# A change to a kernel

A Trainium2 kernel in raw Bass. Each change is traced through the code before it is run; then its result is given, and at the end why.

## The inputs

From the reference program:

~~~python
D_MODEL = 1024
BATCH = 1
SEQ = 1024
DEPTH = 2
CTX_LEN = 256
GRID_W = 64
F32 = jnp.float32
GLA_HEADS = 4
GLA_DK = 64
GLA_DV = 64
GLA_GATE_RANK = 16
GLA_GATE_NORM = 16.0
GLA_CHUNK = 64
DIFF_HEADS = 4
DIFF_DH = 32
DIFF_DV = 2 * DIFF_DH
SWA_HEADS = 8
SWA_KV_HEADS = 2
SWA_Q_PER_KV = SWA_HEADS // SWA_KV_HEADS
SWA_DH = 64
WINDOW = 128
BLOCK = 128
ROPE_BASE = 10000.0
GLA_QK_W = GLA_HEADS * GLA_DK
GLA_V_W = GLA_HEADS * GLA_DV
DIFF_QK_W = DIFF_HEADS * 2 * DIFF_DH
DIFF_V_W = DIFF_HEADS * DIFF_DV
SWA_Q_W = SWA_HEADS * SWA_DH
SWA_KV_W = SWA_KV_HEADS * SWA_DH
IN_SPLITS = (GLA_QK_W, GLA_QK_W, GLA_V_W, GLA_V_W, GLA_GATE_RANK, GLA_GATE_RANK,
             DIFF_QK_W, DIFF_QK_W, DIFF_V_W, SWA_Q_W, SWA_KV_W, SWA_KV_W)
IN_WIDTH = 2 * GLA_QK_W + 2 * GLA_V_W + 2 * GLA_GATE_RANK + 2 * DIFF_QK_W + DIFF_V_W + SWA_Q_W + 2 * SWA_KV_W
MIX_WIDTH = GLA_V_W + DIFF_V_W + SWA_Q_W
FFN_HIDDEN = ((8 * D_MODEL // 3 + 255) // 256) * 256
def setup_inputs(seed: int = 0) -> dict:
    key = jax.random.key(seed)
    ks = jax.random.split(key, 20)
    D = D_MODEL
    def nrm(k, shape, s):
        return jax.random.normal(k, shape, F32) * s
    return {
        'x': nrm(ks[0], (BATCH, SEQ, D), 1.0),
        'c': nrm(ks[1], (BATCH, D), 1.0),
        'ctx': nrm(ks[2], (BATCH, CTX_LEN, D), 1.0),
        'c_ctx': nrm(ks[3], (D,), 1.0),
        'w_ada': nrm(ks[4], (DEPTH, D, 6 * D), 0.5 * D ** -0.5),
        'b_ada': nrm(ks[5], (DEPTH, 6 * D), 0.02),
        'w_in': nrm(ks[6], (DEPTH, D, IN_WIDTH), D ** -0.5),
        'w_gla_gate': nrm(ks[7], (DEPTH, 2, GLA_GATE_RANK, GLA_QK_W), GLA_GATE_RANK ** -0.5),
        'b_gla_gate': nrm(ks[8], (DEPTH, 2, GLA_QK_W), 0.1),
        'gla_norm_g': 1.0 + nrm(ks[9], (DEPTH, GLA_DV), 0.02),
        'diff_lambda': nrm(ks[10], (DEPTH, 4, DIFF_DH), 0.1),
        'diff_norm_g': 1.0 + nrm(ks[11], (DEPTH, DIFF_DV), 0.02),
        'swa_sink': nrm(ks[12], (DEPTH, SWA_HEADS), 0.5),
        'w_out': nrm(ks[13], (DEPTH, MIX_WIDTH, D), MIX_WIDTH ** -0.5 * DN_BETA),
        'ln_g': 1.0 + nrm(ks[14], (DEPTH, 2, D), 0.02),
        'ln_b': nrm(ks[15], (DEPTH, 2, D), 0.02),
        'w_ffn_gate': nrm(ks[16], (DEPTH, D, FFN_HIDDEN), D ** -0.5),
        'w_ffn_up': nrm(ks[17], (DEPTH, D, FFN_HIDDEN), D ** -0.5),
        'w_ffn_down': nrm(ks[18], (DEPTH, FFN_HIDDEN, D), FFN_HIDDEN ** -0.5 * DN_BETA),
    }
def setup_inputs(seed=0):
    import zlib
    import numpy as np
    out = dict(_drawn_inputs(seed))
    spreads = {}
    factors = {'ctx': 5.035,
     'b_ada': 4.993,
     'w_gla_gate': 7.588,
     'b_gla_gate': 8.0,
     'gla_norm_g': 51.24,
     'diff_lambda': 8.0,
     'diff_norm_g': 44.266,
     'swa_sink': 200.0}
    for name, (base, spread) in spreads.items():
        noise = np.random.default_rng([zlib.crc32(name.encode()), seed]).standard_normal(out[name].shape)
        drawn = base * np.exp(spread * noise) if base else spread * noise
        out[name] = __import__('jax').numpy.asarray(drawn.astype(out[name].dtype))
    for name, factor in factors.items():
        out[name] = (out[name] * factor).astype(out[name].dtype)
    return out
~~~

## The kernel

This version passes the check below. Parts that the changes do not touch are left out, as marked.

~~~python
import math
from contextlib import ExitStack
import concourse.bass as bass
import concourse.mybir as mybir
F32 = mybir.dt.float32
F32R = mybir.dt.float32r
I32 = mybir.dt.int32
ALU = mybir.AluOpType
ACT = mybir.ActivationFunctionType
AX = mybir.AxisListType
P = 128
LAYERS = 2
D = 1024
KT = D // P
N_CTX, N_LAT = 256, 1024
T = N_CTX + N_LAT
CTX_TILES, LAT_TILES = N_CTX // P, N_LAT // P
TILES = CTX_TILES + LAT_TILES
BANK = 512
# ... lines 20 to 42 left out
DIFF_HEADS, DIFF_DH = 4, 32
EARLY_HEADS = 3
SWA_HEADS, SWA_Q_PER_KV, SWA_DH = 8, 4, 64
SWA_KEYS = N_CTX + 3 * P
Q_RING = 4
# ... lines 48 to 62 left out
        self.r, self.units, self.before = r, units, before
# ... lines 64 to 77 left out
def allocators(nc, ctx, phase):
    def sb(name, shape, dt=F32):
        return ctx.enter_context(nc.sbuf_tensor(name, shape, dt))
    def ps(name, shape):
        return ctx.enter_context(nc.psum_tensor(name, shape, F32))
    def sem(name):
        return nc.alloc_semaphore(phase + name)
# ... lines 85 to 89 left out
def projection_weights(nc, ctx, layer, ring=None):
    sb, _, sem = allocators(nc, ctx, f"in_w{layer}_")
# ... lines 92 to 100 left out
    sb, _, sem = allocators(nc, ctx, f"ring{layer}_")
# ... lines 102 to 108 left out
def first_norm(nc, t, res):
    with nc.cleanup_on_exit(), ExitStack() as ctx:
        sb, ps, sem = allocators(nc, ctx, "first_")
        uhi, ulo, ident, silu_c, weights = res["uhi"], res["ulo"], res["ident"], res["silu_c"], res["in_weights"]
# ... lines 113 to 134 left out
        c_in, c_silu, cs_set, b_set, eps_set = sem("c_in"), sem("c_silu"), sem("cs_set"), sem("b_set"), sem("eps_set")
# ... lines 136 to 139 left out
        normed, turned, u_done, hi_done, lo_pool, lo_dve = (
# ... lines 141 to 151 left out
        def modulated(u):
# ... lines 153 to 229 left out
        def _(act):
# ... lines 231 to 233 left out
            def normalize(i):
                act.wait_ge(nm_done, i + 1)
                act.activation(h[:, i, :], h[:, i, :], ACT.Identity, scale=rstd[:, i:i + 1], bias=nmu[:, i:i + 1]).then_inc(normed, 1)
            def deviation(i):
                act.wait_ge(mv_done, i + 1)
                act.activation(sd[:, i:i + 1], mv[:, i, 1:2], ACT.Sqrt, bias=eps[:, 0:1]).then_inc(sd_done, 1)
# ... lines 240 to 260 left out
        def _(dve):
# ... lines 262 to 267 left out
            def normalizers(i):
                dve.wait_ge(sd_done, i + 1)
                dve.reciprocal(rstd[:, i:i + 1], sd[:, i:i + 1]).then_inc(rs_done, 1)
                dve.wait_ge(rs_done, i + 1)
                dve.scalar_tensor_tensor(nmu[:, i:i + 1], mv[:, i, 0:1], -1.0, rstd[:, i:i + 1], ALU.mult, ALU.mult).then_inc(nm_done, 1)
# ... lines 273 to 288 left out
            for u in range(len(units)):
                dve.wait_ge(u_done, u + 1)
                dve.tensor_copy(uhi[:, parts(u), columns(u)], modulated(u)).then_inc(hi_done, 1)
                if low_by_dve(u):
                    dve.wait_ge(hi_done, u + 1)
                    dve.tensor_tensor(ulo[:, parts(u), columns(u)], modulated(u), uhi[:, parts(u), columns(u)].bitcast(F32), ALU.subtract).then_inc(lo_dve, 1)
def norm_tiles(nc, t, res, kind, layer, tiles, last):
    with nc.cleanup_on_exit(), ExitStack() as ctx:
        sb, ps, sem = allocators(nc, ctx, f"norm_{kind}{layer}_")
        nm = f"norm_{kind}{layer}_"
        post = kind != "input"
        attn = kind == "attention"
        modulated = not last
# ... lines 302 to 306 left out
        streams = [0, 1] if tiles[0] == 0 else [1]
        next_mod = {"input": (layer, 0, 1), "attention": (layer, 3, 4), "ffn": (layer + 1, 0, 1)}[kind]
        gate_at = 2 if attn else 5
        ln_at = 0 if attn else 1
        uhi, ulo, ident = res["uhi"], res["ulo"], res["ident"]
# ... lines 312 to 314 left out
        gate = sb(nm + "gate", [P, 2, D]) if post else None
        lng = sb(nm + "lng", [P, D]) if post else None
        lnb = sb(nm + "lnb", [P, D]) if post else None
        shift = sb(nm + "shift", [P, 2, KT])
        scale = sb(nm + "scale", [P, 2, KT])
# ... lines 320 to 325 left out
        if attn:
# ... lines 327 to 330 left out
            Y = ps(nm + "y", [P, 2, D])
# ... lines 332 to 339 left out
            acc = ps(nm + "ada_acc", [P, 2, BANK])
        ada_in = [sem(f"ada_in{s}") for s in range(2)] if post else res["inputs"]["ada_in"]
        bias_in = [sem(f"bias_in{s}") for s in range(2)]
# ... lines 343 to 349 stand in the diff
        gated, summed = sem("gated"), sem("summed")
        st_done, mv_done, sd_done, rs_done, nm_done, normed = (
            [sem(n + str(j)) for j in range(2)] for n in ("st_done", "mv_done", "sd_done", "rs_done", "nm_done", "normed"))
        centered, h_done = sem("centered"), sem("h_done")
# ... lines 354 to 360 stand in the diff
            return i - first_pair + u // 2
        def has_chunk(i, u, live, lag):
            return chunked and live(lag) and (not isinstance(i, int) or i + u // 2 >= first_chunks)
# ... lines 364 to 386 left out
        def first_tile(i, u):
            return isinstance(i, int) and i == first_pair and u == 0
        @block.sync
        def _(sp):
# ... lines 391 to 394 left out
            def step(i, r, live):
# ... lines 396 to 408 left out
                if live(0):
                    s = r % 2
                    if attn and not first_tile(i, r):
                        wait_count(sp, mix_lo, count(i, r) - 1)
                        mixed_columns(sp, i, s)
                    if post or not isinstance(i, int) or count(i, r) > 2:
                        wait_count(sp, summed if post else normed[1], count(i, r) - 2)
                        sp.dma_start(hres[:, s, :], src_rows(i, s)).then_inc(h_in[s], 16)
                if post and live(NEXT) and not late(i, r - NEXT):
                    u = r - NEXT
                    sp.wait_ge(h_done, count(i, u))
# ... lines 420 to 438 left out
        def _(pe):
            def step(i, r, live):
                if attn and live(PROD):
                    u, s = r - PROD, (r - PROD) % 2
                    pe.wait_ge(mix_lo, count(i, u))
                    wait_count(pe, gated, count(i, u) - 2)
# ... lines 445 to 461 left out
                if live(NEXT) and not late(i, r - NEXT):
                    u = r - NEXT
                    s = u % 2
                    pe.wait_ge(normed[1], count(i, u))
                    wait_count(pe, u_done, count(i, u) - 2)
# ... lines 467 to 469 left out
            if modulated:
                stagger(pe, step)
        @block.vector
        def _(dve):
            for j in range(KT // 4, KT // 2):
# ... lines 475 to 482 stand in the diff
                for half in range(2):
                    dve.bn_stats(stats[:, s, j, half, :], src[:, s, half * BANK:(half + 1) * BANK]).then_inc(st_done[j], 1)
                wait_apart(dve, st_done[j], 2 * count(i, u), passed)
                dve.bn_aggr(mv[:, s, j, :], stats[:, s, j, :, :]).then_inc(mv_done[j], 1)
            def inverse(i, u, j):
                s = u % 2
                dve.wait_ge(sd_done[j], count(i, u))
                dve.reciprocal(rstd[:, s, j:j + 1], sd[:, s, j:j + 1]).then_inc(rs_done[j], 1)
                dve.wait_ge(rs_done[j], count(i, u))
            def normalizers(i, u, j):
                s = u % 2
                inverse(i, u, j)
                dve.scalar_tensor_tensor(nmu[:, s, j:j + 1], mv[:, s, j, 0:1], -1.0, rstd[:, s, j:j + 1], ALU.mult, ALU.mult).then_inc(nm_done[j], 1)
            def step(i, r, live):
                if post and live(NEXT) and not late(i, r - NEXT):
                    normalizers(i, r - NEXT, 1)
                if post and live(SUM):
                    u, s = r - SUM, (r - SUM) % 2
                    wait_count(dve, h_out[s], 16 * slot_count(i, u))
                    if modulated:
                        wait_count(dve, normed[1], count(i, u) - 2)
                    if attn:
                        dve.wait_ge(y_done, count(i, u))
# ... lines 506 to 511 stand in the diff
                    dve.scalar_tensor_tensor(h[:, s, :], hres[:, s, :], ALPHA, h[:, s, :], ALU.mult, ALU.add).then_inc(summed, 1)
                    if not late(i, u):
                        dve.wait_ge(summed, count(i, u))
                        statistics(i, u, 0, h)
                        dve.wait_ge(mv_done[0], count(i, u))
                        dve.scalar_tensor_tensor(h[:, s, :], h[:, s, :], mv[:, s, 0, 0:1], lng[:, :], ALU.subtract, ALU.mult).then_inc(centered, 1)
                        inverse(i, u, 0)
                        dve.wait_ge(centered, count(i, u))
# ... lines 520 to 525 stand in the diff
                    statistics(i, u, 1, h)
                if not post and live(SPLIT):
                    u, s = r - SPLIT, (r - SPLIT) % 2
                    dve.wait_ge(u_done, count(i, u))
                    dve.tensor_copy(uhi[:, :, bass.ds(i * 2 * P + u * P, P)], x[:, s, :].rearrange("p (k n) -> p k n", k=KT)).then_inc(u_hi, 1)
                if not post and live(NEXT):
                    normalizers(i, r - NEXT, 1)
# ... lines 533 to 539 left out
            stagger(dve, step)
        @block.scalar
        def _(act):
# ... lines 543 to 550 stand in the diff
                act.activation(sd[:, s, j:j + 1], mv[:, s, j, 1:2], ACT.Sqrt, bias=eps[:, 0:1]).then_inc(sd_done[j], 1)
            def normalize(i, u):
                s = u % 2
                act.wait_ge(nm_done[1], count(i, u))
                wait_count(act, u_lo, count(i, u) - 2)
                act.activation(x[:, s, :], h[:, s, :], ACT.Identity, scale=rstd[:, s, 1:2], bias=nmu[:, s, 1:2]).then_inc(normed[1], 1)
            def step(i, r, live):
                if post and live(NEXT) and not late(i, r - NEXT):
                    normalize(i, r - NEXT)
                if attn and live(0) and not first_tile(i, r):
                    s = r % 2
                    act.wait_ge(mix_in, 16 * count(i, r))
                    wait_count(act, y_done, count(i, r) - 2)
# ... lines 564 to 569 stand in the diff
                                           scale=scale[:, stream(i, u), k:k + 1], bias=shift[:, stream(i, u), k:k + 1])
                    m.then_inc(u_done, 1)
                if post and live(SUM) and not late(i, r - SUM):
                    deviation(i, r - SUM, 0)
                if post and live(SPLIT) and not late(i, r - SPLIT):
                    u, s = r - SPLIT, (r - SPLIT) % 2
                    act.wait_ge(u_done, count(i, u))
                    act.copy(uhi[:, :, bass.ds(i * 2 * P + u * P, P)], x[:, s, :].rearrange("p (k n) -> p k n", k=KT)).then_inc(u_hi, 1)
                if post and live(SUM) and not late(i, r - SUM):
                    deviation(i, r - SUM, 1)
                if not post and live(NEXT):
                    deviation(i, r - NEXT, 1)
                    normalize(i, r - NEXT)
            stagger(act, step)
        @block.gpsimd
# ... lines 585 to 600 stand in the diff
                    pool.wait_ge(mix_hi, count(i, r))
                    pool.tensor_tensor(mlo[:, s, :, :], mix[:, :, :], mhi[:, s, :, :].bitcast(F32), ALU.subtract).then_inc(mix_lo, 1)
                if modulated and live(SPLIT) and not late(i, r - SPLIT):
                    u, s = r - SPLIT, (r - SPLIT) % 2
                    at = bass.ds(i * 2 * P + u * P, P)
                    pool.wait_ge(u_hi, count(i, u))
                    pool.tensor_tensor(ulo[:, :, at], x[:, s, :].rearrange("p (k n) -> p k n", k=KT), uhi[:, :, at].bitcast(F32), ALU.subtract).then_inc(u_lo, 1)
            stagger(pool, step)
def input_projection(nc, t, res, layer, begun, loaded):
    with nc.cleanup_on_exit(), ExitStack() as ctx:
        sb, ps, sem = allocators(nc, ctx, f"in{layer}_")
        nm = f"in{layer}_"
        uhi, ulo, ident = res["uhi"], res["ulo"], res["ident"]
# ... lines 614 to 624 left out
        gate = sb(nm + "gate", [P, 2, BANK])
# ... lines 626 to 737 left out
        def _(pool):
# ... lines 739 to 748 left out
            def split(n):
                s = n % 2
                pool.wait_ge(w_hi, n + 1)
                pool.tensor_tensor(wlo[:, s, :, :], raw[:, s, :].rearrange("p (k n) -> p k n", k=KT),
                                   whi[:, s, :, :].bitcast(F32), ALU.subtract).then_inc(w_ready, 1)
# ... lines 754 to 820 left out
        def _(act):
            def split(n):
                s = n % 2
                act.wait_ge(raw_in[s], n // 2 * 16 + 16)
                if n >= 2:
                    act.wait_ge(chunk_done, number_of_last(n - 2) + 1)
                act.copy(whi[:, s, :, :], raw[:, s, :].rearrange("p (k n) -> p k n", k=KT)).then_inc(w_hi, 1)
# ... lines 828 to 839 left out
            def finish_plain(n):
# ... lines 841 to 845 left out
                if n == LAST:
                    first, last = chunks_of(n)[0], chunks_of(n)[-1]
# ... lines 848 to 982 left out
    sb, _, sem = allocators(nc, ctx, f"early{layer}_")
# ... lines 984 to 1005 left out
def gated_linear_attention(nc, t, res, layer, tiles):
    with nc.cleanup_on_exit(), ExitStack() as ctx:
        sb, ps, sem = allocators(nc, ctx, f"gla{layer}_")
        nm = f"gla{layer}_"
        ident = res["ident"]
        H, STEPS, RING = 4, 5, 3
        NS = H * STEPS
        HALF = P // 2
# ... lines 1014 to 1030 left out
        S = sb(nm + "S", [P, 2, NCH, HALF])
# ... lines 1032 to 1047 left out
        zeroed, eps_set = sem("zeroed"), sem("eps_set")
# ... lines 1049 to 1077 left out
        for name, engine in ((("output", H - 1), "act"), (("mean", 1), "act"), (("root", 1), "dve")):
            plan(name, engine, 1)
        at = {name: n for n, name in enumerate(order)}
# ... lines 1081 to 1111 left out
        UP, DOWN = slice(0, HALF), slice(HALF, P)
# ... lines 1113 to 1513 left out
    sb, _, sem = allocators(nc, ctx, f"local{layer}_")
# ... lines 1515 to 1538 left out
def sliding_window_attention(nc, t, res, layer, tiles):
    with nc.cleanup_on_exit(), ExitStack() as ctx:
        sb, ps, sem = allocators(nc, ctx, f"swa{layer}_")
# ... lines 1542 to 1544 left out
        LAG, RING, PTS = 2, 3, 9
        scale = SWA_DH ** -0.5
# ... lines 1547 to 1575 left out
        scores, shifted, exp_done = sem("scores"), sem("shifted"), sem("exp_done")
# ... lines 1577 to 1671 left out
        def _(pe):
            pe.wait_ge(k_in, 64)
            def score(n, j):
# ... lines 1675 to 1680 left out
                st = qhl[:, b % Q_RING, 2 * j + g, :]
# ... lines 1682 to 1698 left out
            def weigh(b, c):
                last = c == key_tiles[2 * b] - 1
# ... lines 1701 to 1738 left out
        def _(act):
            def exponential(n, j):
# ... lines 1741 to 1746 left out
                act.activation(pr[:, n % RING, j, 0:keys], sneg[:, u % 2, 0:keys], ACT.Exp, bias=neg[:, n % RING, j:j + 1],
                               scale=-1.0, accum_out=den[:, n % RING, j:j + 1]).then_inc(exp_done, 1)
# ... lines 1749 to 1801 left out
        def _(dve):
# ... lines 1803 to 1806 left out
            def shift(n, j):
# ... lines 1808 to 1856 left out
def differential_attention(nc, t, res, layer, tiles):
    with nc.cleanup_on_exit(), ExitStack() as ctx:
        sb, ps, sem = allocators(nc, ctx, f"diff{layer}_")
# ... lines 1860 to 1865 left out
        scale = DIFF_DH ** -0.5
# ... lines 1867 to 1897 left out
        const_in, v_in = sem("const_in"), sem("v_in")
# ... lines 1899 to 2125 left out
def swiglu(nc, t, res, layer, last):
    with nc.cleanup_on_exit(), ExitStack() as ctx:
        sb, ps, sem = allocators(nc, ctx, f"ffn{layer}_")
        nm = f"ffn{layer}_"
        uhi, ulo, Y, ident = res["uhi"], res["ulo"], res["y"], res["ident"]
        G = FFN_GROUPS
        passes = [[CHUNKS[0]] if last else [CHUNKS[0], CHUNKS[2]], [CHUNKS[1]]]
        WIDTH = sum(tn for _, tn in passes[0])
        Q = 2 * G
# ... lines 2135 to 2138 left out
        NT = len(normed_tiles)
        left_tiles = [tt for t0, tn in passes[1] for tt in range(t0 // P, (t0 + tn) // P)]
        NL = len(left_tiles)
        all_tiles = normed_tiles + left_tiles
# ... lines 2143 to 2146 left out
        sg = sb(nm + "silu", [P, 2, BANK])
# ... lines 2148 to 2150 left out
        gate = sb(nm + "mod_gate", [P, D])
        lng = sb(nm + "lng", [P, D])
        lnb = sb(nm + "lnb", [P, D])
# ... lines 2154 to 2163 left out
        shift = sb(nm + "shift", [P, 2, KT])
        scale = sb(nm + "scale", [P, 2, KT])
# ... lines 2166 to 2171 left out
        GT = ps(nm + "gate", [P, 2, BANK])
        UP = ps(nm + "up", [P, 2, BANK])
# ... lines 2174 to 2178 left out
        const_in, gate_in, h_in, h_out = sem("const_in"), sem("gate_in"), sem("h_in"), sem("h_out")
        left_in = [sem(f"left_in{m}") for m in range(4)]
        eps_set, one_plus = sem("eps_set"), sem("one_plus")
# ... lines 2182 to 2184 left out
        turned, u_done, u_hi, u_lo, u_rest = sem("turned"), sem("u_done"), sem("u_hi"), sem("u_lo"), sem("u_rest")
# ... lines 2186 to 2197 left out
        def x_of(k):
            return xs[(k - NT) % 2] if k >= NT else x
# ... lines 2200 to 2219 left out
        GATE, UPPER, DOWN = (0, 2), (1, 3), (4, 5)
# ... lines 2221 to 2233 left out
        def norm_tile(q):
            return group_of.index(q - G) if q - G in group_of else None
        @block.sync
        def _(sp):
# ... lines 2238 to 2256 left out
            def load_late_constants():
                for dst, at in ((late_shift, 3), (late_scale, 4)):
                    sp.dma_start(dst[:, :], t["mod"][layer, 0, at * D:(at + 1) * D].rearrange("(k p) -> p k", p=P)).then_inc(late_in, 16)
                sp.dma_start(late_lng[:, :], t["ln_g"][layer, 0:1, :].to_broadcast([P, D])).then_inc(late_in, 16)
                sp.dma_start(late_lnb[:, :], t["ln_b"][layer, 0:1, :].to_broadcast([P, D])).then_inc(late_in, 16)
# ... lines 2262 to 2264 left out
            for q in range(Q):
                if 0 < q <= LATE:
                    store_late(q - 1)
                if q == LATE + 1:
                    load_residual(0)
                    sp.dma_start(lng[:, :], t["ln_g"][layer, 1:2, :].to_broadcast([P, D])).then_inc(ln_in, 16)
                    sp.dma_start(lnb[:, :], t["ln_b"][layer, 1:2, :].to_broadcast([P, D])).then_inc(ln_in, 16)
# ... lines 2272 to 2289 left out
            sp.wait_ge(*split_done(Q * 6 - 1))
# ... lines 2291 to 2293 left out
            for m in range(NL):
                if m == 2:
                    sp.wait_ge(y_done, y_group(Q - 2))
# ... lines 2297 to 2302 left out
            sp.wait_ge(h_out, 16 * (NT + NL))
        @block.scalar
        def _(act):
            def split(q, j):
                w = weight(q, j)
                if w >= 3:
                    before, i = order[w - 3]
                    if i in GATE:
                        act.wait_ge(gate_done, last_unit(before, GATE.index(i)) + 1)
                    elif i in UPPER:
                        act.wait_ge(up_done, last_unit(before, UPPER.index(i)) + 1)
                    else:
                        act.wait_ge(y_done, y_group(before))
                act.wait_ge(raw_in[w % 2], (w // 2 + 1) * 16)
                act.copy(whi[:, w % 3, :], raw[:, w % 2, :]).then_inc(w_hi, 1)
            def silu(q, f):
                for c, (t0, tn) in enumerate(chunks_of(q, f)):
                    n = unit(q, f, c)
                    act.wait_ge(gate_done, n + 1)
                    if n >= 2:
                        act.wait_ge(hid_ready, n - 1)
                    act.activation(sg[:, n % 2, 0:tn], GT[:, n % 2, 0:tn], ACT.Silu).then_inc(silu_done, 1)
            def deviation(k, j):
                act.wait_ge(mv_done[j], k + 1)
                if k:
                    act.wait_ge(rs_done[j], k)
                act.activation(sd[:, j:j + 1], mv[:, j, 1:2], ACT.Sqrt, bias=eps[:, 0:1]).then_inc(sd_done[j], 1)
            def normalize(k):
                act.wait_ge(nm_done, k + 1)
                if k:
                    act.wait_ge(u_lo, k if k <= NT else k - 1)
                else:
                    act.wait_ge(late_lo, LATE)
                act.activation(x_of(k)[:, :], Y[:, all_tiles[k], :], ACT.Identity, scale=rstd[:, 1:2], bias=nmu[:, 0:1]).then_inc(normed, 1)
            def modulate(k, parts=range(KT)):
                act.wait_ge(turned, k + 1)
                for i in parts:
# ... lines 2340 to 2345 stand in the diff
                    act.wait_ge(late_rs_done, 2 * (k - 1) + j + 1)
                act.activation(late_sd[:, j:j + 1], late_mean[:, j, 1:2], ACT.Sqrt, bias=eps[:, 0:1]).then_inc(late_sd_done, 1)
            def late_normalize(k):
# ... lines 2349 to 2351 left out
                act.activation(x[:, :], late_h[:, k, :], ACT.Identity, scale=late_rstd[:, 1:2], bias=late_nmu[:, 0:1]).then_inc(late_normed, 1)
            def late_modulate(k):
                act.wait_ge(late_plus, 1)
                act.wait_ge(late_turned, k + 1)
                for i in range(KT):
                    m = act.activation(x[:, i * P:(i + 1) * P], TR[:, i, :], ACT.Identity, scale=late_scale[:, i:i + 1], bias=late_shift[:, i:i + 1])
                m.then_inc(late_u, 1)
                at = slice(late_tiles[k] * P, (late_tiles[k] + 1) * P)
                act.wait_ge(late_u, k + 1)
                act.copy(uhi[:, :, at], x[:, :].rearrange("p (k n) -> p k n", k=KT)).then_inc(late_hi, 1)
            split(0, GATE[0])
            split(0, UPPER[0])
            act.wait_ge(eps_set, 1)
            late_deviation(0, 0)
            for q in range(Q):
                k = norm_tile(q)
                turning = k is not None and not last
                silu(q, 0)
                if 0 < q < Q - 1:
                    split(q - 1, DOWN[1])
                if q < LATE:
                    if q:
                        late_deviation(q, 0)
                    late_deviation(q, 1)
# ... lines 2376 to 2384 stand in the diff
                    split(q + 1, GATE[0])
# ... lines 2386 to 2408 stand in the diff
                if not last:
                    if m:
                        modulate(k - 1)
                        high_part(k - 1)
                    deviation(k, 1)
                    normalize(k)
            if not last:
                modulate(NT + NL - 1, range(KT // 2))
                high_part(NT + NL - 1)
        @block.gpsimd
        def _(pool):
            pool.memset(eps[:, :], EPS).then_inc(eps_set, 1)
            def late_low_part(k):
                at = slice(late_tiles[k] * P, (late_tiles[k] + 1) * P)
                pool.wait_ge(late_hi, k + 1)
                pool.tensor_tensor(ulo[:, :, at], x[:, :].rearrange("p (k n) -> p k n", k=KT), uhi[:, :, at].bitcast(F32), ALU.subtract).then_inc(late_lo, 1)
            def split(q, j):
                w = weight(q, j)
                pool.wait_ge(w_hi, w + 1)
                pool.tensor_tensor(wlo[:, w % 3, :], raw[:, w % 2, :], whi[:, w % 3, :].bitcast(F32), ALU.subtract).then_inc(w_ready, 1)
            def hidden(q, f):
                for c, (t0, tn) in enumerate(chunks_of(q, f)):
                    n = unit(q, f, c)
                    cols = slice(hidden_at(q, f) + columns(q, f, c).start, hidden_at(q, f) + columns(q, f, c).stop)
# ... lines 2433 to 2436 left out
            def low_part(k):
                at = slice(all_tiles[k] * P, (all_tiles[k] + 1) * P)
                pool.wait_ge(u_hi, k + 1)
                pool.tensor_tensor(ulo[:, :, at], x_of(k)[:, :].rearrange("p (k n) -> p k n", k=KT), uhi[:, :, at].bitcast(F32), ALU.subtract).then_inc(u_lo, 1)
            split(0, UPPER[0])
            if not last:
                for st in range(2):
# ... lines 2444 to 2458 stand in the diff
                else:
                    split(q - 1, DOWN[0])
                    split(q - 1, DOWN[1])
                hidden(q, 1)
                if q < Q - 2:
                    split(q, DOWN[0])
            split(Q - 1, DOWN[0])
            split(Q - 1, DOWN[1])
        @block.tensor
        def _(pe):
            def turn(k):
# ... lines 2470 to 2472 left out
                if k > NT:
                    pe.wait_ge(u_done, k - 1)
                for i in range(KT):
                    mm = pe.transpose(turned_of(k)[:, i, :], x_of(k)[:, i * P:(i + 1) * P], ident[:, :])
                mm.then_inc(turned, 1)
            def gate_and_up(q, f):
                for j, bank, done, freed in ((GATE[f], GT, gate_done, silu_done), (UPPER[f], UP, up_done, mul_done)):
                    w = weight(q, j)
                    high, low = [a[:, w % 3, :].rearrange("p (k n) -> p k n", k=KT) for a in (whi, wlo)]
                    pe.wait_ge(*split_done(w))
                    for c, (t0, tn) in enumerate(chunks_of(q, f)):
                        n = unit(q, f, c)
                        if n >= 2:
                            pe.wait_ge(freed, n - 1)
                        for k in range(KT):
                            mm = product(pe, bank[:, n % 2, 0:tn], high[:, k, :], low[:, k, :],
                                         uhi[:, k, t0:t0 + tn], ulo[:, k, t0:t0 + tn], k == 0, k == KT - 1)
                        mm.then_inc(done, 1)
            def down(q):
                pe.wait_ge(*split_done(weight(q, DOWN[1])))
                for n, (c, tt, at) in enumerate(tiles_of(q)):
# ... lines 2494 to 2504 left out
                    if q == Q - 1 and n == 2 and not last:
                        turn(NT)
# ... lines 2507 to 2513 left out
            for q in range(Q):
                if q == G:
                    pe.wait_ge(late_lo, LATE)
                gate_and_up(q, 0)
                if 0 < q < Q - 1:
# ... lines 2519 to 2527 stand in the diff
                pe.wait_ge(silu_done, last_unit(Q - 1, 1) + 1)
                for m in range(1, NL):
                    turn(NT + m)
        @block.vector
        def _(dve):
            def statistics(k, j):
                y = Y[:, all_tiles[k], :]
# ... lines 2535 to 2544 left out
            def normalizers(k):
                inverse(k, 1)
                dve.scalar_tensor_tensor(nmu[:, 0:1], mv[:, 1, 0:1], -1.0, rstd[:, 1:2], ALU.mult, ALU.mult).then_inc(nm_done, 1)
            def residual(k):
                y = Y[:, all_tiles[k], :]
                dve.wait_ge(gate_in, 16 * len({stream(i) for i in range(k + 1)}))
                dve.wait_ge(y_added, y_group(G - 1) if k < NT else y_count(Q - 1, k - NT, 1))
                dve.tensor_tensor(y, y, gate[:, :], ALU.mult).then_inc(gated, 1)
                dve.wait_ge(gated, k + 1)
                if k < NT:
                    dve.wait_ge(h_in, 16 * (k + 1))
                else:
                    dve.wait_ge(left_in[k - NT], 16)
# ... lines 2558 to 2578 stand in the diff
                    dve.wait_ge(silu_done, n + 1)
                    dve.wait_ge(up_done, n + 1)
                    dve.tensor_tensor(sg[:, n % 2, 0:tn], UP[:, n % 2, 0:tn], sg[:, n % 2, 0:tn], ALU.mult).then_inc(mul_done, 1)
            def accumulate(q, n):
                tt = tiles_of(q)[n][1]
                for half in range(2):
                    cols = slice(half * BANK, (half + 1) * BANK)
                    dve.wait_ge(y_done, y_count(q, n, half))
                    if q % G == 0:
                        dve.tensor_copy(Y[:, tt, cols], ACC[:, half, :]).then_inc(y_added, 1)
                    else:
                        if n == 0 and half == 0:
                            dve.wait_ge(y_added, y_group(q - 1))
                        dve.tensor_tensor(Y[:, tt, cols], ACC[:, half, :], Y[:, tt, cols], ALU.add).then_inc(y_added, 1)
# ... lines 2593 to 2619 left out
            for q in range(Q):
                k = norm_tile(q)
                if q < LATE:
                    late_norm(q)
# ... lines 2624 to 2640 stand in the diff
            def low_part(k):
                at = slice(all_tiles[k] * P, (all_tiles[k] + 1) * P)
                dve.wait_ge(u_hi, k + 1)
                dve.tensor_tensor(ulo[:, :, at], x_of(k)[:, :].rearrange("p (k n) -> p k n", k=KT), uhi[:, :, at].bitcast(F32), ALU.subtract).then_inc(u_lo, 1)
            for m in range(NL + 1):
                k = NT + m
                if m < NL:
                    accumulate(Q - 1, m)
                if m and not last:
# ... lines 2650 to 2655 stand in the diff
                        normalizers(k)
                        low_part(k - 1)
                        break
                    low_part(k - 1)
            if not last:
                k = NT + NL - 1
                dve.wait_ge(turned, k + 1)
                for i in range(KT // 2, KT):
                    m = dve.tensor_scalar(x_of(k)[:, i * P:(i + 1) * P], turned_of(k)[:, i, :],
                                          scale[:, stream(k), i:i + 1], shift[:, stream(k), i:i + 1], ALU.mult, ALU.add)
                m.then_inc(u_rest, 1)
                low_part(k)
def build(nc, t):
    with ExitStack() as outer:
        outer.enter_context(nc.allow_non_contiguous_dma(reason="columns of modulation and gate biases: a few KB"))
        ident = outer.enter_context(nc.sbuf_tensor("ident", [P, P], F32))
        res = {"ident": ident, "silu_c": outer.enter_context(nc.sbuf_tensor("silu_c", [P, KT, 2], F32))}
# ... lines 2673 to 2679 left out
        def operand(ctx, name):
            res["uhi"] = ctx.enter_context(nc.sbuf_tensor(name + "_uhi", [P, KT, T], F32R))
            res["ulo"] = ctx.enter_context(nc.sbuf_tensor(name + "_ulo", [P, KT, T], F32R))
        everything = list(range(TILES))
        for layer in range(LAYERS):
            last = layer == LAYERS - 1
# ... lines 2686 to 2693 left out
            with nc.cleanup_on_exit():
# ... lines 2695 to 2702 left out
                with nc.cleanup_on_exit(), ExitStack() as ctx:
                    operand(ctx, f"second{layer}")
                    res["ring"] = raw_ring(nc, ctx, layer)
                    with ExitStack() as inner:
                        res["late_h"] = inner.enter_context(nc.sbuf_tensor(f"late{layer}_h", [P, 2, D], F32))
                        norm_tiles(nc, t, res, "attention", layer, tiles, False)
                        res["y"] = inner.enter_context(nc.sbuf_tensor(f"y{layer}", [P, TILES, D], F32))
# ... lines 2710 to 2763 left out
    at = np.cumsum([0, 256, 256, 256, 256, 16, 16, 256, 256, 256, 512, 128, 128])
# ... lines 2765 to 2802 left out
~~~

## The check

Each version is built for the chip and then run in the instruction-level simulator with its race detector on. The run must end, and the outputs must be finite and agree with the reference within bounds. A version can fail by a data race, a semaphore race, a deadlock, NaN or inf, wrong values, a read of memory that it has not written, or a refusal by the build. The simulator fills memory that was never written with NaN and refuses most reads of bytes that still belong to an earlier tile.

## Change 1, to the kernel above

~~~diff
--- before.py
+++ after.py
@@ -343,7 +343,7 @@
         product_done, row_done = sem("product_done"), sem("row_done")
         row_out = [sem(f"row_out{s}") for s in range(2)]
         passed, sp_passed = sem("passed"), sem("sp_passed")
-        const_in, eps_set, one_plus = sem("const_in"), sem("eps_set"), sem("one_plus")
+        rows_in, columns_in, eps_set, one_plus = sem("rows_in"), sem("columns_in"), sem("eps_set"), sem("one_plus")
         h_in = [sem(f"h_in{s}") for s in range(2)] if post else res["inputs"]["h_in"]
         mix_in, mix_hi, mix_lo = outproj["mix_in"], outproj["mix_hi"], outproj["mix_lo"]
         y_done = sem("y_done")
@@ -354,7 +354,8 @@
         turned, u_done, u_hi, u_lo = sem("turned"), sem("u_done"), sem("u_hi"), sem("u_lo")
         h_out = [sem(f"h_out{s}") for s in range(2)]
         block = ctx.enter_context(nc.Block())
-        const_loads = 16 * ((2 * len(streams) if modulated else 0) + (2 + len(streams) if post else 0))
+        row_loads = 16 * (2 + len(streams))
+        column_loads = 16 * 2 * len(streams)
         def count(i, u):
             return (i - first_pair) * 2 + u + 1
         def slot_count(i, u):
@@ -475,8 +476,8 @@
                 rows = pair_of_rows(j)
                 dve.wait_ge(outproj["w_hi"], j + 1)
                 dve.tensor_tensor(wolo[:, rows, :], outproj["wraw"][:, rows, :], wohi[:, rows, :].bitcast(F32), ALU.subtract).then_inc(outproj["lo_dve"], 1)
-            dve.wait_ge(const_in, const_loads)
-            if modulated:
+            def scales():
+                dve.wait_ge(columns_in, column_loads)
                 dve.tensor_scalar(scale[:, streams[0]:2, :], scale[:, streams[0]:2, :], 1.0, None, ALU.add).then_inc(one_plus, 1)
             def statistics(i, u, j, src):
                 s = u % 2
@@ -506,6 +507,8 @@
                         y = Y[:, s, :]
                     else:
                         y = res["y"][:, bass.ds(i * 2 + u, 1), :].rearrange("p a b -> p (a b)")
+                    if count(i, u) == 1:
+                        dve.wait_ge(rows_in, row_loads)
                     dve.tensor_tensor(h[:, s, :], y, gate[:, stream(i, u), :], ALU.mult).then_inc(gated, 1)
                     dve.wait_ge(gated, count(i, u))
                     dve.wait_ge(h_in[s], 16 * (slot_count(i, u) + 1))
@@ -520,6 +523,8 @@
                         dve.scalar_tensor_tensor(h[:, s, :], h[:, s, :], rstd[:, s, 0:1], lnb[:, :], ALU.mult, ALU.add).then_inc(h_done, 1)
                         dve.wait_ge(h_done, count(i, u))
                         statistics(i, u, 1, h)
+                    if count(i, u) == 1:
+                        scales()
                 if not post and live(NEXT):
                     u = r - NEXT
                     dve.wait_ge(h_in[u % 2], 16 * (slot_count(i, u) + 1))
@@ -543,8 +548,6 @@
             act.wait_ge(eps_set, 1)
             for sem_, value in mix_stored:
                 act.wait_ge(sem_, value)
-            if modulated:
-                act.wait_ge(one_plus, 1)
             def deviation(i, u, j):
                 s = u % 2
                 act.wait_ge(mv_done[j], count(i, u))
@@ -564,6 +567,8 @@
                     act.copy(mhi[:, s, :, :], mix[:, :, :]).then_inc(mix_hi, 1)
                 if live(SPLIT) and not late(i, r - SPLIT):
                     u, s = r - SPLIT, (r - SPLIT) % 2
+                    if count(i, u) == 1:
+                        act.wait_ge(one_plus, 1)
                     act.wait_ge(turned, count(i, u))
                     for k in range(KT):
                         m = act.activation(x[:, s, k * P:(k + 1) * P], TR[:, s, k, :], ACT.Identity,
@@ -585,16 +590,12 @@
         def _(pool):
             pool.memset(eps[:, :], EPS).then_inc(eps_set, 1)
             for st in streams:
-                if modulated:
-                    for dst, at in ((shift, next_mod[1]), (scale, next_mod[2])):
-                        pool.dma_start(dst[:, st, :], t["mod"][next_mod[0], 1 - st, at * D:(at + 1) * D].rearrange("(k p) -> p k", p=P)).then_inc(const_in, 16)
-                if post:
-                    pool.dma_start(gate[:, st, :], t["mod"][layer, 1 - st:2 - st, gate_at * D:(gate_at + 1) * D].to_broadcast([P, D])).then_inc(const_in, 16)
-            if post:
-                pool.dma_start(lng[:, :], t["ln_g"][layer, ln_at:ln_at + 1, :].to_broadcast([P, D])).then_inc(const_in, 16)
-                pool.dma_start(lnb[:, :], t["ln_b"][layer, ln_at:ln_at + 1, :].to_broadcast([P, D])).then_inc(const_in, 16)
-            if not post:
-                pool.wait_ge(const_in, const_loads)
+                pool.dma_start(gate[:, st, :], t["mod"][layer, 1 - st:2 - st, gate_at * D:(gate_at + 1) * D].to_broadcast([P, D])).then_inc(rows_in, 16)
+            pool.dma_start(lng[:, :], t["ln_g"][layer, ln_at:ln_at + 1, :].to_broadcast([P, D])).then_inc(rows_in, 16)
+            pool.dma_start(lnb[:, :], t["ln_b"][layer, ln_at:ln_at + 1, :].to_broadcast([P, D])).then_inc(rows_in, 16)
+            for st in streams:
+                for dst, at in ((shift, next_mod[1]), (scale, next_mod[2])):
+                    pool.dma_start(dst[:, st, :], t["mod"][next_mod[0], 1 - st, at * D:(at + 1) * D].rearrange("(k p) -> p k", p=P)).then_inc(columns_in, 16)
             def step(i, r, live):
                 if attn and live(0) and not first_tile(i, r):
                     s = r % 2
@@ -2340,6 +2341,12 @@
                     m = act.activation(x_of(k)[:, i * P:(i + 1) * P], turned_of(k)[:, i, :], ACT.Identity,
                                        scale=scale[:, stream(k), i:i + 1], bias=shift[:, stream(k), i:i + 1])
                 m.then_inc(u_done, 1)
+            def high_part(k):
+                at = slice(all_tiles[k] * P, (all_tiles[k] + 1) * P)
+                act.wait_ge(u_done, k + 1)
+                if k == NT + NL - 1:
+                    act.wait_ge(u_rest, 1)
+                act.copy(uhi[:, :, at], x_of(k)[:, :].rearrange("p (k n) -> p k n", k=KT)).then_inc(u_hi, 1)
             def late_deviation(k, j):
                 act.wait_ge(late_mean_done, 2 * k + j + 1)
                 if k:
@@ -2376,9 +2383,6 @@
                     late_normalize(q)
                 if k is not None:
                     deviation(k, 0)
-                if turning:
-                    deviation(k, 1)
-                    normalize(k)
                 split(q, GATE[1])
                 split(q, UPPER[1])
                 if q + 1 < Q:
@@ -2386,23 +2390,21 @@
                 if q < LATE:
                     late_modulate(q)
                 if turning:
+                    deviation(k, 1)
+                    normalize(k)
+                silu(q, 1)
+                if q + 1 < Q:
+                    split(q + 1, UPPER[0])
+                if turning:
                     if k == 0:
                         act.wait_ge(one_plus, 1)
                     modulate(k)
-                silu(q, 1)
-                if q + 1 < Q:
-                    split(q + 1, UPPER[0])
+                    high_part(k)
                 if q < Q - 2:
                     split(q, DOWN[0])
             for q in range(Q - 2, Q):
                 split(q, DOWN[0])
                 split(q, DOWN[1])
-            def high_part(k):
-                at = slice(all_tiles[k] * P, (all_tiles[k] + 1) * P)
-                act.wait_ge(u_done, k + 1)
-                if k == NT + NL - 1:
-                    act.wait_ge(u_rest, 1)
-                act.copy(uhi[:, :, at], x_of(k)[:, :].rearrange("p (k n) -> p k n", k=KT)).then_inc(u_hi, 1)
             for m in range(NL):
                 k = NT + m
                 deviation(k, 0)
@@ -2444,15 +2446,15 @@
                     for dst, at in ((shift, 0), (scale, 1)):
                         pool.dma_start(dst[:, st, :], t["mod"][layer + 1, 1 - st, at * D:(at + 1) * D].rearrange("(k p) -> p k", p=P)).then_inc(const_in, 16)
             for q in range(Q):
+                if 0 < q < Q - 1:
+                    split(q - 1, DOWN[1])
                 if 0 < q <= LATE:
                     late_low_part(q - 1)
-                if not last and norm_tile(q - 1) is not None:
-                    low_part(norm_tile(q - 1))
-                if 0 < q < Q - 1:
-                    split(q - 1, DOWN[1])
                 split(q, GATE[1])
                 hidden(q, 0)
                 split(q, UPPER[1])
+                if not last and norm_tile(q - 1) is not None:
+                    low_part(norm_tile(q - 1))
                 if q + 1 < Q:
                     split(q + 1, GATE[0])
                     split(q + 1, UPPER[0])
@@ -2519,9 +2521,9 @@
                     down(q - 1)
                 if q < LATE:
                     late_turn(q)
+                gate_and_up(q, 1)
                 if norm_tile(q) is not None and not last:
                     turn(norm_tile(q))
-                gate_and_up(q, 1)
             down(Q - 2)
             down(Q - 1)
             if not last:
@@ -2558,21 +2560,19 @@
                 dve.scalar_tensor_tensor(y, hres[:, :] if k < NT else residuals[k - NT], ALPHA, y, ALU.mult, ALU.add).then_inc(summed, 1)
                 dve.wait_ge(summed, k + 1)
                 statistics(k, 0)
-            def shifted(k):
+            def centre(k):
                 y = Y[:, all_tiles[k], :]
                 dve.wait_ge(ln_in, 32)
                 dve.wait_ge(mv_done[0], k + 1)
                 dve.scalar_tensor_tensor(y, y, mv[:, 0, 0:1], lng[:, :], ALU.subtract, ALU.mult).then_inc(centered, 1)
+            def shifted(k):
+                y = Y[:, all_tiles[k], :]
                 inverse(k, 0)
                 dve.wait_ge(centered, k + 1)
                 dve.scalar_tensor_tensor(y, y, rstd[:, 0:1], lnb[:, :], ALU.mult, ALU.add).then_inc(h_done, 1)
                 if not last:
                     dve.wait_ge(h_done, k + 1)
                     statistics(k, 1)
-            def high_part(k):
-                at = slice(all_tiles[k] * P, (all_tiles[k] + 1) * P)
-                dve.wait_ge(u_done, k + 1)
-                dve.tensor_copy(uhi[:, :, at], x[:, :].rearrange("p (k n) -> p k n", k=KT)).then_inc(u_hi, 1)
             def multiply(q, f):
                 for c, (t0, tn) in enumerate(chunks_of(q, f)):
                     n = unit(q, f, c)
@@ -2624,17 +2624,17 @@
                 if q == LATE and not last:
                     dve.wait_ge(const_in, 64)
                     dve.tensor_scalar(scale[:, :, :], scale[:, :, :], 1.0, None, ALU.add).then_inc(one_plus, 1)
-                if not last and norm_tile(q - 1) is not None:
-                    high_part(norm_tile(q - 1))
                 if k is not None:
                     residual(k)
-                    shifted(k)
-                    if not last:
-                        normalizers(k)
+                    centre(k)
                 multiply(q, 0)
                 if 0 < q < Q - 1:
                     for n in range(len(tiles_of(q - 1))):
                         accumulate(q - 1, n)
+                if k is not None:
+                    shifted(k)
+                    if not last:
+                        normalizers(k)
                 multiply(q, 1)
             for n in range(len(tiles_of(Q - 2))):
                 accumulate(Q - 2, n)
@@ -2650,6 +2650,7 @@
                     normalizers(k - 1)
                 if m < NL:
                     residual(k)
+                    centre(k)
                     shifted(k)
                 if 0 < m < NL and not last:
                     if m == NL - 1:
~~~

### Trace

1. Hunks in order.
 - `norm_tiles`: `const_in` becomes `rows_in` and `columns_in`.
 - `const_loads` becomes `row_loads` and `column_loads`.
 - DVE: the initial wait goes, and the `scale` increment moves into `scales()`.
 - DVE: `rows_in` is waited for before the first `gate` read, and `scales()` is called after the first tile's statistics.
 - ACT: the wait on `one_plus` moves to the first modulation.
 - Pool: row DMAs are issued first, column DMAs after, with the `post` and `modulated` conditions gone.
 - `swiglu` ACT: `high_part` is defined earlier; `deviation(k,1)`, `normalize`, `modulate` and `high_part` move around `silu(q,1)`.
 - Pool: `late_low_part` and `low_part` move behind splits.
 - PE: `turn` moves behind `gate_and_up(q,1)`.
 - DVE: `centre` is cut from `shifted`, the DVE `high_part` goes, and `shifted`/`normalizers` move behind `accumulate`. The tail calls `centre(k)` too.

2. Semaphore totals in `norm_tiles`. With two streams, the rows are 2 gates plus `lng` and `lnb`: 4 DMAs, 64, and `row_loads = 16 * (2 + 2)` = 64. The columns are 2 x 2 DMAs, 64, and `column_loads` = 64. With one stream the values are 48 and 32, from 3 and 2 DMAs. Each wait is for the full total, which the Trainium skill's DMA page requires, since a partial count does not say which bytes landed. Both totals agree.

3. First readers of the rows and columns. At `count == 1` DVE waits `rows_in` and then reads `gate`; `lng` and `lnb` are read later by DVE, behind the same wait. `scale` is incremented behind `columns_in`, and `one_plus` then releases ACT, which reads `scale` and `shift`. The `shift` DMAs are covered because `one_plus` follows the complete `columns_in`. Does ACT's wait form a cycle? DVE reaches `scales()` after `statistics(i, u, 1, h)` of tile 0. That needs `sd_done[0]`, which ACT gives by `deviation(i, r - SUM, 0)` for the same tile. The modulation of tile 0 needs `turned`, hence `normed[1]`, hence DVE's `normalizers`. DVE issues those in a step with lag NEXT, and `scales()` depends on no output of the modulation. No cycle appears.

4. Do the conditions hold once only? `count(i, u) == 1` with integer `i` is true for `i = first_pair`, `u = 0`. A middle integer trip (`first_pair + 1`, `u = 0`) gives 3. The neighbouring code guards with `isinstance(i, int)`, as in `first_tile`, so `i` may be a loop value. The new tests lack that guard. If such a comparison were taken as true, `scale` would grow by 1 on every loop pass. `stagger` and the type of its loop value are left out, so this cannot be decided; it remains a risk. That the first pair is handed in as an integer fits `first_tile`.

5. Unconditional loads. `gate` is `None` unless `post`, so a call with kind `"input"` would break. The only printed call is `norm_tiles(nc, t, res, "attention", layer, tiles, False)`, with `post` and `modulated` both true. `first_norm` does the first input norm, and `swiglu` loads `t["mod"][layer + 1, ...]` itself for the next one. Other calls would stand in omitted lines; none is printed.

6. `swiglu` split order. ACT per middle q: (q-1,DOWN1), (q,GATE1), (q,UPPER1), (q+1,GATE0), (q+1,UPPER0), (q,DOWN0). Pool after the change gives the same list. The 3-slot ring frees as follows: UPPER1(q) needs `y_done` of q-1, GATE0(q+1) the same, UPPER0(q+1) needs the gate of GATE1(q), and DOWN0(q) the up of UPPER1(q). PE issues `down(q-1)` before `gate_and_up(q, 1)`, so these waits look only backwards.

7. Does the moved `shifted` deadlock with ACT? In iteration q with tile k, DVE runs `residual`, `centre`, `multiply(q,0)`, `accumulate(q-1)`, `shifted`, `normalizers`, `multiply(q,1)`. `multiply(q,0)` needs `silu(q,0)`, first on ACT. `accumulate` needs `down(q-1)`, which needs DOWN1 split by ACT and Pool, now first in Pool's iteration. `inverse(k,0)` needs `deviation(k, 0)`, which ACT issues before GATE1. ACT then splits UPPER1 after `down(q-1)`, for which DVE frees ACC in `accumulate`, before `shifted`. `deviation(k,1)` follows `statistics(k,1)`. Nothing turns back.

8. `normalize(k)` against Pool. It waits `u_lo >= k`, so Pool must finish `low_part(k-1)`, now after GATE1, `hidden(q,0)` and UPPER1. ACT issued both splits before `normalize(k)`, and `hidden(q,0)` needs `multiply(q,0)`. `low_part(k-1)` waits `u_hi >= k`, given by ACT one norm tile earlier. This closes.

9. PE `turn(k)` after `gate_and_up(q,1)`. In the second half there is one chunk, so a unit n waits for units up to n-2, that is `silu` and `mul` of (q-1,1). Hence `gate_and_up(q,1)` needs no `silu(q,1)`. ACT's `silu(q,1)` comes before `modulate(k)`, which waits `turned`; PE issues the gate products first. After the loop PE has `down(Q-2)` and `down(Q-1)`, whose ACT splits follow the loop's `modulate`, while the loop's `turn` precedes them on PE. Closed.

10. `late_low_part(q-1)` behind DOWN1(q-1), for q = 1, 2: at q = 1 ACT splits DOWN1 before its late deviation and `late_normalize(q)`, and at q = 2 ACT has neither of these. Pool therefore gets past the split before any ACT wait on `late_lo` can matter.

11. Removed DVE `high_part` waited `u_done`, and so ordered DVE after ACT's reads of `rstd` and `nmu`. What replaces that? `normalizers(k)` runs `inverse(k,1)`, parallel to the tail's use of `sd_done[1]`; ACT's `deviation(k,1)` follows `normalize(k-1)` on the same queue. ACT waited meanwhile on `turned`, which PE produces from the normalized tile, so `normalize(k-1)` is complete. `inverse` itself is left out, but deviation's `rs_done[j]` wait is its counterpart. The writes of `nmu` and `rstd[:,1]` thus stay behind their readers.

12. New ACT `high_part` in the loop. It reads `x_of(k)` in SBUF and writes `uhi`, F32R, by a copy, the form `late_modulate` already uses. Same-engine read after write: `act.wait_ge(u_done, k + 1)` follows `m.then_inc(u_done, 1)` on the last of eight in-order activations. The Trainium skill states ScalarE's queue is strict FIFO. WAR on `uhi`: first-half matmuls precede `turn(k)` on PE, whose matmuls complete in program order per the same skill, and ACT waited `turned`. `u_hi` gets one increment per tile from ACT only. The next overwrite of `x` waits `u_lo`, behind Pool's read, and follows ACT's own copy.

13. `centre` and `shifted` in the loop: Y of tile k is written, then `accumulate` writes pass-1 tiles, which are other tiles; `shifted` waits `centered, k + 1`. `mv[:, 0]` is read by `centre` before the next `statistics(k+1,0)`. The tail calls `centre(k)` then `shifted(k)`, the old sequence. `one_plus` for k = 0 is waited before `modulate`; DVE raised it at `q == LATE`.

14. SP's stores of Y stand in omitted lines. If SP waited `h_done` ahead of loads that `down(q-1)` needs, the later `h_done` could stall; no printed line shows that.

15. Weighing: no printed line yields a failure. The riskiest new access is ACT's in-loop `high_part` write of `uhi`, closed by `act.wait_ge(u_done, k + 1)` behind `turned`. The open risks are the unguarded `count(i, u) == 1` on a loop value and SP's unseen waits. The forecast is a pass.

Verdict before the run: it passes the check (chance of passing: 74 in 100).

### Result

The version passed the check. It also gave the right result on a Trainium2 chip.

## Why change 1 passed

A near version failed with a data race:

~~~text
RaceCondition: Single-core race (core 0)
READ(norm_attention0_gate) without proper synchronization with prior op WRITE(norm_attention0_gate) that updates norm_attention0_rows_in to 16, but this READ only waited on norm_attention0_rows_in >= 0 since its last clear or decrement (180 increments before that are not counted). The prior op is SDMA packets on SWDGE queue 0 (qPoolDynamic) engines 0,1,2,3,4,5,6,7,8,9,10,11,12,13,14,15 (#4 on engine 0).
[cut]
~~~

From that version to this one:

~~~diff
--- before.py
+++ after.py
@@ -508,5 +508,5 @@
                     else:
                         y = res["y"][:, bass.ds(i * 2 + u, 1), :].rearrange("p a b -> p (a b)")
-                    if first_tile(i, u):
+                    if count(i, u) == 1:
                         dve.wait_ge(rows_in, row_loads)
                     dve.tensor_tensor(h[:, s, :], y, gate[:, stream(i, u), :], ALU.mult).then_inc(gated, 1)
@@ -524,5 +524,5 @@
                         dve.wait_ge(h_done, count(i, u))
                         statistics(i, u, 1, h)
-                    if first_tile(i, u):
+                    if count(i, u) == 1:
                         scales()
                 if not post and live(NEXT):
@@ -568,5 +568,5 @@
                 if live(SPLIT) and not late(i, r - SPLIT):
                     u, s = r - SPLIT, (r - SPLIT) % 2
-                    if first_tile(i, u):
+                    if count(i, u) == 1:
                         act.wait_ge(one_plus, 1)
                     act.wait_ge(turned, count(i, u))
~~~

The likeliest break is the test that selects the first tile. In the lagged stages `u` is `r - SUM` or `r - SPLIT`, so it can be negative: `(r - SUM) % 2`, `i + u // 2` and `bass.ds(i * 2 + u, 1)` all treat a tile as the pair `i` plus a signed offset. The first tile may then arrive as `i = first_pair + 1`, `u = -2`. By `count`, that is (1) * 2 - 2 + 1 = 1, while `first_tile` asks for `i == first_pair and u == 0` and is false. The value of SUM is not printed, so this pair is an example.

The near version used `first_tile` there. Its message reports a READ of `norm_attention0_gate` that waited only on `rows_in >= 0`, against the DMA that writes `gate`: `dve.wait_ge(rows_in, row_loads)` was evidently never emitted ahead of it. The message names the memory and semaphore; that the reader is the `gate` multiply on DVE follows from the code. `scales()` and `act.wait_ge(one_plus, 1)` had the same test; their consequences were not run to a message.

With `count(i, u) == 1` the wait for 64 (two streams) or 48 (one) stands before the first read. The deciding rule comes from the code (`count`) and the message; the DMA page adds that only the full count shows the data landed.

The trace in hindsight. The forecast was right. Step 3 closed the row and column reads by assuming that the waits at `count == 1` are emitted, and step 4 should have tested that. It tried only `u = 0`: `first_pair` gives 1 and `first_pair + 1` gives 3. It never tried a negative `u`, the case for which `count` is needed. It held up `first_tile` as the safer neighbour, yet that test raced. Its doubt about a loop value rested on the left-out `stagger`; the pass shows no harm from it in this run. Step 5 on other calls and step 14 on SP's waits also rested on left-out lines; the pass settles both for this build. Steps 6 to 13 close the `swiglu` moves soundly.

To carry over. When a one-time wait moves from a preamble into a lagged pipeline step, evaluate its guard with the lagged, possibly negative index, and check that it is true exactly at the first tile's read.
